# A change to a kernel

A Trainium2 kernel in raw Bass. Each change is traced through the code before it is run; then its result is given, and at the end why.

## The inputs

From the reference program:

~~~python
D_MODEL = 1024
BATCH = 1
SEQ = 512
DEPTH = 2
N_MEM = 256
BLOCK_Q = 128
MIX_WIDTH = D_MODEL
MEM_WIDTH = D_MODEL // 4
MAIN_WIDTH = MIX_WIDTH - MEM_WIDTH
MEM_HEADS = 4
MEM_DIM = MEM_WIDTH // MEM_HEADS
MLA_V = 64
MLA_HEADS = MAIN_WIDTH // MLA_V
MLA_NOPE = 64
MLA_ROPE = 32
MLA_QK = MLA_NOPE + MLA_ROPE
Q_LORA = 384
KV_LORA = 256
ROPE_THETA = 10000.0
MAX_POS_OFFSET = 4096
FOX_DIM = 64
FOX_HEADS = MAIN_WIDTH // FOX_DIM
EPS = 1e-6
N_A = (DEPTH + 1) // 2
N_B = DEPTH // 2
A_IN = Q_LORA + KV_LORA + MLA_ROPE + MEM_WIDTH + MIX_WIDTH
B_IN = 3 * MAIN_WIDTH + FOX_HEADS + MEM_WIDTH + MIX_WIDTH
CHUNK = 64
HGRN_BLOCK = 16
SB_BLOCK = 128
N_EVEN = (DEPTH + 1) // 2
N_ODD = DEPTH // 2
A_HEADS = 4
A_DK = 128
A_DV = 128
A_QK = A_HEADS * A_DK
A_V = A_HEADS * A_DV
B_HEADS = 4
B_HD = 128
B_WIDTH = B_HEADS * B_HD
P_EVEN = 2 * A_QK + 2 * A_V + 3 * B_WIDTH
MIX_EVEN = A_V + B_WIDTH
C_HEADS = 8
C_DQK = 64
C_DV = 128
C_QK = C_HEADS * C_DQK
C_V = C_HEADS * C_DV
def setup_inputs(seed=0):
    out = dict(first_inputs(seed))
    for name, value in second_inputs(seed + 1).items():
        if name != "x":
            out[name + "_2"] = value
    return out
def setup_inputs(seed=0):
    import zlib
    import numpy as np
    out = dict(_drawn_inputs(seed))
    spreads = {}
    factors = {'norm_pre': 2.839,
     'norm_post': 4.898,
     'mem_norm': 8.0,
     'q_norm_a': 6.825,
     'kv_norm_a': 4.431,
     'ada_b_2': 2.892,
     'norm_mix_g_2': 8.0,
     'norm_ffn_g_2': 8.0,
     'hgrn_norm_g_2': 8.0,
     'odd_conv_b_2': 64.0,
     'odd_norm_g_2': 64.0,
     'ffn_conv_b_2': 21.402,
     'final_g_2': 8.195,
     'odd_conv_w_2': 5.505}
    for name, (base, spread) in spreads.items():
        noise = np.random.default_rng([zlib.crc32(name.encode()), seed]).standard_normal(out[name].shape)
        drawn = base * np.exp(spread * noise) if base else spread * noise
        out[name] = jnp.asarray(drawn.astype(out[name].dtype))
    for name, factor in factors.items():
        out[name] = (out[name] * factor).astype(out[name].dtype)
    return out
~~~

## The kernel

This version passes the check below. Parts that the changes do not touch are left out, as marked.

~~~python
from contextlib import ExitStack
import numpy as np
import concourse.bass as bass
from concourse import mybir
P = 128
S = 512
NB = S // P
D = 1024
KT = D // P
M = 256
DEPTH = 2
EPS = 1e-6
HEADS = 12
MEM_HEADS = 4
Q_LORA, KV_LORA, ROPE, NOPE = 384, 256, 32, 64
MLA_SCALE = float(NOPE + ROPE) ** -0.5
HD = 64
# ... lines 18 to 23 left out
GROUP = 32
RING = 3
SPLIT = 2
# ... lines 27 to 42 left out
WIDE = [S - P * j for j in range(NB)]
OFF = [0, 512, 896, 1152]
# ... lines 45 to 89 left out
    before = np.where(t <= s, -1e30, 0.0).astype(np.float32)
# ... lines 91 to 97 left out
    def add(chunks, behind=()):
# ... lines 99 to 156 left out
def keys(h, i):
    return (i + 1) * P if h < HEADS else M
def column(h, i):
    return keys(h, 0) if i == 1 else 0
# ... lines 161 to 164 left out
        self.eng, self.seen = eng, {}
# ... lines 166 to 169 left out
class Chain:
    def __init__(self, eng, sem):
        self.eng, self.sem, self.n = eng, sem, 0
    def step(self, ins):
        ins.then_inc(self.sem, 1)
# ... lines 175 to 177 left out
    def link(self, ins):
        self.step(ins)
        self.settle()
def two_block_kernel(nc, a, out):
# ... lines 182 to 185 left out
    with ExitStack() as ctx:
        def sb(name, shape, dt=F32):
# ... lines 188 to 196 left out
        identb = sb("identb", [P, P], BF16)
        causal = sb("causal", [P, P], BF16)
        not_before = sb("not_before", [P, P], BF16)
        vecs = sb("vecs", [P, VEC_TILES * P])
        cs = sb("cs", [P, KT])
# ... lines 202 to 204 left out
        sq = sb("sq", [P, 2, S])
# ... lines 206 to 210 left out
        nmx = sb("nmx", [P, 2, NB])
# ... lines 212 to 247 left out
        rt, qr = at("rt", 48, 4, S), at("qr", 106, HEADS * ROPE // P, S)
        qf, kf = at("qf", 0, HEADS, S), at("kf", 24, HEADS, S)
        v1 = at("v1", 48, NB, MAIN)
        gate = at("gate", 60, KT, S)
        qm = at("qm", 76, 2, S)
        probs = at("probs", 80, 2, PACK)
        probsT = at("probsT", 90, TURNED, TURN)
# ... lines 255 to 261 stand in the diff
        qb, kb, vb = (at(n, 48 + 8 * i, 4, S) for i, n in enumerate(("qb", "kb", "vb")))
        xe = pair("xe", 72, 88, KT, S)
        tmp_e = at("tmp_e", 104, 2, S)
        pb = at("pb", 104, HG_HEADS, S)
        hx = [at("hx0", 112, HG_HEADS, S), at("hx1", 32, HG_HEADS, S)]
# ... lines 267 to 300 left out
        emptied = {"act": sem("emptied_by_act"), "dve": sem("emptied_by_dve"),
# ... lines 302 to 310 left out
        nmx_ready, rinv_ready, probs_ready = sem("neg_max_ready"), sem("inverse_sum_ready"), sem("probs_ready")
# ... lines 312 to 341 left out
        def wait_emptied(eng, key):
            _, owner, nth, _ = tiles[index[key]]
            eng.wait_ge(emptied[owner], nth + 1)
# ... lines 345 to 355 left out
        def _(eng):
# ... lines 357 to 359 left out
            def free(n):
                _, who, nth, _ = tiles[n]
                if who in emptied:
                    pe.wait_ge(emptied[who], nth + 1)
# ... lines 364 to 387 left out
            def side(key, owner, last):
                if last is None:
                    pe.wait_ge(ssq_taken, counts["hn"])
                else:
                    wait_emptied(pe, last)
# ... lines 393 to 400 left out
            def done(ins):
                ins.then_inc(filled, 1)
# ... lines 403 to 414 left out
            def chunk_done(m, part=None):
                released[m] = (filled, len(tiles)) if part is None else (w_part, part)
            def ada_sums(lag):
                while counts["sum"] + 2 <= counts["ada"] - lag:
                    j = counts["sum"]
                    pe.wait_ge(ada_done, j + 2)
                    if j:
                        pe.wait_ge(ada_kept, j // 2)
                    for n in range(2):
                        src = acc[:, (j + n) % ACC, :].rearrange("p (h g c) -> p g h c", h=2, g=NB)
                        for g in range(NB):
                            mm = eng.matmul(mod_bank[g * GROUP:(g + 1) * GROUP, SUMS * n:SUMS * (n + 1)], ones[:, 0:GROUP],
                                            src[:, g], start=True, stop=True, skip_group_check=True)
                    mm.then_inc(ada_summed, 2)
                    counts["sum"] += 2
# ... lines 430 to 435 left out
            def features(key, owner, ws, cols, xs, kts, ready, n=S):
                b = bank(key, owner)
                for k in range(kts):
                    pe.wait_ge(xl_ready, SPLIT_AT[ready] + k + 1)
                    mm = three(b[0:cols.stop - cols.start, 0:n], ws, cols, xs, k, slice(0, n), k == 0, k == kts - 1)
                done(mm)
# ... lines 442 to 453 left out
            def norm_spread(last_use, groups=NB):
# ... lines 455 to 466 left out
                for g in range(groups):
                    pick = ident[0:rows, g * GROUP:g * GROUP + 1].to_broadcast([rows, P])
                    mm = eng.matmul(b[:, g * P:(g + 1) * P], pick, var[0:rows, k % 2, :], start=(g == 0), stop=(g == groups - 1),
                                    skip_group_check=True)
                done(mm)
                counts["spread"] += 1
            def ssq(t, total):
# ... lines 474 to 478 left out
                group_sums(sq[:, i % 2, :], range(NB), t == 0, t == total - 1).then_inc(sq_used, 1)
# ... lines 480 to 539 left out
            for k in range(4):
# ... lines 541 to 544 left out
                group_sums(sq[:, i % 2, 0:M], range(2), k == 0, False)
                group_sums(sq[:, i % 2, M:2 * M], range(2), False, k == 3).then_inc(sq_used, 1)
                counts["sq"] += 1
# ... lines 548 to 586 left out
            for c in range(2):
                m, ws = chunk("in_a.cq")
                wide([("cq", 2 * c + t) for t in range(2)], "act", ws, xa, KT, "x_a")
                chunk_done(m)
                if c == 0:
                    turn_keys()
                ada_sums(1)
            m, ws = chunk("in_a.kr")
            features(("cq", 4), "act", ws, slice(0, P), xa, KT, "x_a")
            for t in range(2):
                ssq(t, 3)
            features(("kr",), "act", ws, slice(P - NOPE, P + ROPE), xa, KT, "x_a")
            chunk_done(m)
            ssq(2, 3)
            ada_sums(1)
            m, ws = chunk("in_a.qm")
            features(("in_a.qm", 0), "act", ws, slice(0, P), xa, KT, "x_a")
# ... lines 604 to 606 left out
            features(("in_a.qm", 1), "act", ws, slice(P, 2 * P), xa, KT, "x_a")
            chunk_done(m)
            norm_spread((cq_normed, 5))
            ada_sums(1)
# ... lines 611 to 615 left out
            for j in range(3):
                features(("qr", j), "act", ws, slice(j * P, (j + 1) * P), cqs, 3, "cq")
            chunk_done(m)
            h = 0
            for pairs in (3, 3):
                m, ws = chunk("q_nope")
                for j in range(pairs):
                    features(("q", h), "act", ws, slice(j * P, (j + 1) * P), cqs, 3, "cq")
# ... lines 624 to 627 left out
                        done(eng.matmul(b[:, :], rot4, qr[:, h // 2 - 1, :], start=True, stop=True))
                chunk_done(m)
            m, ws = chunk("kv_up")
            for t in range(6):
# ... lines 632 to 643 stand in the diff
                        wait_emptied(pe, ("kT", DEPTH - 1))
                    for g, blocks in enumerate(BLOCKS):
                        b = bank(("s", l, h, g), "act")
                        for i in blocks:
# ... lines 648 to 657 stand in the diff
                                mm = eng.matmul(b[:, at_col:at_col + n], qm[rows, g_ // 2, i * P:(i + 1) * P],
                                                km[rows, l, g_ // 2, :], start=first, stop=last,
                                                skip_group_check=True)
                        done(mm)
                def transposes(h):
                    par = h % 2
                    for g, blocks in enumerate(BLOCKS):
                        b = bank(("t", l, h, g), "dve" if g == 2 else "act")
                        if g < 2:
                            pe.wait_ge(probs_ready, (l * 16 + h) * (NB - 1) + blocks[-1] + 1)
                        else:
                            pe.wait_ge(last_ready, l * 16 + h + 1)
                        for i in blocks:
                            for j in range(keys(h, i) // P):
                                src = packed(h, i) + j * P
                                to = column(h, i) + j * P
                                t = eng.transpose(b[:, to:to + P], probs[:, par, src:src + P], ident)
                        done(t)
                def apply(pair, part):
# ... lines 677 to 690 left out
                    nk = NB if heads[0] < HEADS else 2
                    for j in applied(pair, part):
                        first = j * P if heads[0] < HEADS else 0
                        for h in heads:
                            o = ssq_bank[HD * (h % 2):HD * (h % 2) + HD, first:S]
                            at_col = j * turned(h) + first
                            if h < HEADS:
                                v = v1[:, j, h * HD:(h + 1) * HD]
                            else:
                                v = vm[:, l, j, (h - HEADS) * HD:(h - HEADS + 1) * HD]
                            mm = eng.matmul(o, v, probsT[:, h % TURNED, at_col:at_col + S - first], start=(j == 0),
# ... lines 702 to 706 left out
                def outputs(c, m, ws, ts, ks):
                    for k in ks:
                        pe.wait_ge(xl_ready, SPLIT_AT[ready] + k + 1)
                        for t in ts:
# ... lines 711 to 713 left out
                                       k == KT - 1)
                            if k == KT - 1:
                                opened_at(places[c, t], (stage, 2 * c + t), "act")
                                tile_chunk[-1] = m
# ... lines 718 to 723 stand in the diff
                        warm(1, aside=True)
                    if h >= 1:
                        transposes(h - 1)
                apply(6, 1)
                first = chunk(stage)
                outputs(0, *first, range(2), range(5))
                transposes(15)
                outputs(0, *first, range(2), range(5, 7))
# ... lines 732 to 735 left out
                outputs(0, *first, range(2), range(7, KT))
                chunk_done(first[0])
                ada_sums(1)
                outputs(1, *second, range(1), range(6, KT))
                outputs(1, *second, range(1, 2), range(KT))
                chunk_done(second[0])
                ada_sums(1)
# ... lines 743 to 749 stand in the diff
                    m, ws = chunk(stage)
                    if c < 3:
                        wide([(stage, 2 * c + t) for t in range(2)], "act", ws, ys, KT, ready)
                    else:
                        for t in range(2):
                            features((stage, 2 * c + t), "act", ws, slice(t * P, (t + 1) * P), ys, KT, ready)
                    chunk_done(m)
                    ada_sums(1)
# ... lines 758 to 770 left out
            m, ws = chunk("in_b.gate")
            wide([("in_b.gate", t) for t in range(2)], "dve", ws, xb, KT, "x_b", behind=lambda k: ssq(k, KT))
            chunk_done(m)
            m, ws = chunk("in_b.f")
            features(("f",), "dve", ws, slice(0, P), xb, KT, "x_b")
            chunk_done(m)
# ... lines 777 to 780 left out
                            start=True, stop=True))
            ada_sums(1)
            project("in_b.v", 3, "act", "x_b", xb, tok=True, lag=1)
            project("in_b.qm", 1, "dve", "x_b", xb, lag=1)
            project("in_b.gate", 3, "dve", "x_b", xb, lag=1, t=2)
# ... lines 786 to 800 stand in the diff
                project("even." + name, 2, "act", "x_even", xe, lag=1)
            project("even.ia", 2, "act", "x_even", xe, tok=True, lag=1)
            ada_sums(0)
            def level(name, lhs, rhs):
                for h in range(HG_HEADS):
                    b = bank(name + (h,), "dve")
                    for j in range(NB):
                        c = slice(j * P, (j + 1) * P)
                        mm = eng.matmul(b[:, c], lhs[:, h, c], rhs[:, h, c], start=(j == 0), stop=(j == NB - 1),
                                        skip_group_check=True)
# ... lines 811 to 817 left out
            def outer(n):
                pe.wait_ge(hx_ready, n + 1)
                for h in range(HG_HEADS):
# ... lines 821 to 826 left out
                    for i, (keys, at_col, toks) in enumerate(pairs):
                        mm = eng.matmul(b[:, at_col:at_col + toks.stop - toks.start], X[:, h, keys], X[:, h, toks],
                                        start=(i == 0), stop=(i == 1), skip_group_check=True)
# ... lines 830 to 832 left out
            for name in ("qb", "kb"):
                for c in range(2):
                    m, ws = chunk("even." + name)
                    for t in range(2):
                        features(("even." + name, 2 * c + t), "act", ws, slice(t * P, (t + 1) * P), xe, KT, "x_even")
                        if t == 1:
                            chunk_done(m)
# ... lines 840 to 842 left out
            for c in range(2):
                m, ws = chunk("even.vb")
                for blk in range(NB):
                    tokens(("even.vb", c, blk), "act", ws, slice(0, CHUNK), xe, KT, blk, "x_even")
                    if steps and blk % 2:
                        step = steps.pop(0)
                        step[0](*step[1:])
                chunk_done(m)
# ... lines 851 to 855 left out
            def spread(b, columns, h):
                places = b[:, :].rearrange("p (g j r) -> p g j r", j=NB, r=GROUP)
                for j in range(NB):
                    at_col = j * GROUP + h
                    mm = eng.transpose(places[:, :, j, :], columns[:, at_col:at_col + 1].to_broadcast([P, P]), ident)
                return mm
            def recurrent_output(h):
# ... lines 863 to 865 left out
                for j in range(NB):
                    c = slice(j * P, (j + 1) * P)
                    eng.matmul(b[:, c], va[:, j, hs], at_d[:, h, c], start=(j == 0), stop=False, skip_group_check=True)
                eng.matmul(b[:, P:2 * P], va[:, 0, hs], at_1[:, h, 0:P], start=False, stop=False, skip_group_check=True)
                eng.matmul(b[:, 3 * P:S], va[:, 2, hs], at_1[:, h, P:2 * P], start=False, stop=False,
                           skip_group_check=True)
                eng.matmul(b[:, M:S], va[:, 0, hs], at_2[:, h, 0:M], start=False, stop=False, skip_group_check=True)
                done(eng.matmul(b[:, M:S], va[:, 1, hs], at_2[:, h, M:S], start=False, stop=True,
                                skip_group_check=True))
            def stick_scores(h):
                wait_emptied(pe, ("even.kb", 3))
                for j in range(3):
                    zs[j] = bank(("z", h, j), "scores")
                    for i in range(j, NB):
                        nb, c0 = TRI_BANK[i]
                        if nb == j:
                            mm = eng.matmul(zs[j][:, c0:c0 + WIDE[i]], kb[:, h, i * P:(i + 1) * P],
                                            qb[:, h, i * P:S], start=(c0 == 0), stop=(i == NB - 1 or j < 2),
                                            skip_group_check=True)
                    done(mm)
            def stick_later_keys(h):
                pe.wait_ge(soft_masked, h + 1)
                for j in range(NB):
# ... lines 889 to 892 left out
                    mm = eng.matmul(zs[nb][:, c0:c0 + WIDE[j]], nincl, src, start=False, stop=(j == NB - 1),
                                    skip_group_check=True)
# ... lines 895 to 948 left out
            def out_second(stage, parts, xs, ready, last, between=None):
                for c in range(4):
# ... lines 951 to 957 left out
                    for i in range(parts):
# ... lines 959 to 965 left out
                        for k, t in order:
# ... lines 967 to 969 left out
                            for b in bs[t:t + 1]:
                                first, end = k0 + k == 0, (i == parts - 1 and k == kt - 1)
# ... lines 972 to 1020 left out
            def ml_weights(pair):
                for j in range(3):
                    bs = [bank(("qk", 2 * pair + n, j), "dve") for n in range(2)]
                    for i in range(j, NB):
                        nb, c0 = TRI_BANK[i]
                        if nb == j:
                            for n, b in enumerate(bs):
                                rows = slice(64 * n, 64 * n + 64)
                                mm = eng.matmul(b[:, c0:c0 + WIDE[i]], qkc[rows, 4 + pair, i * P:(i + 1) * P],
                                                qkc[rows, pair, i * P:S], start=(c0 == 0), stop=(i == NB - 1 or j < 2),
                                                skip_group_check=True)
# ... lines 1032 to 1107 left out
        def take(eng, key, owner):
            n = index[key]
            assert tiles[n][1] == owner
            eng.wait_ge(filled, n + 1)
            return tiles[n][3]
# ... lines 1113 to 1116 left out
        def transposed(eng, who, l, h, owner):
            for g in (0, 1) if owner == "act" else (2,):
# ... lines 1119 to 1121 left out
                for i in BLOCKS[g]:
# ... lines 1123 to 1126 left out
                    dst = rows.rearrange("p (j n) -> p j n", j=nk)[:, :, skip * P:(skip + 1) * P]
                    ins = eng.activation(dst, src, ACT.Copy) if owner == "act" else eng.tensor_copy(dst, src)
                ins.then_inc(emptied[owner], 1)
        @block.sync
        def _(eng):
# ... lines 1132 to 1135 left out
            for n, (name, src, kt, cols) in enumerate(plan):
# ... lines 1137 to 1141 left out
                dst = ring[:, n % RING, 0:kt * cols].rearrange("p (t n) -> p t n", t=kt)
# ... lines 1143 to 1147 left out
                eng.dma_start(dst, src).then_inc(landed[n % RING], 16)
# ... lines 1149 to 1155 left out
        def _(eng):
# ... lines 1157 to 1162 left out
            eng.dma_start(bf[0:HEADS, 0:1], a["b_f"].rearrange("a h -> h a")).then_inc(loaded_p, 16)
# ... lines 1164 to 1182 left out
            def empty(key, out, func=ACT.Copy, part=None, owner="act", **kw):
                split_weights(tile_chunk[index[key]] + 2)
                b = take(act, key, owner)
                eng.activation(out, b[:, :] if part is None else b[part], func, **kw).then_inc(emptied[owner], 1)
            def high(src, dst, sem_in=None, value=0):
                if sem_in is not None:
                    act.wait_ge(sem_in, value)
                eng.activation(dst, src, ACT.Copy).then_inc(xh_ready, 1)
# ... lines 1191 to 1194 left out
            def square(src, t=None):
# ... lines 1196 to 1198 left out
                eng.activation(sq[:, i % 2, :], src, ACT.Square).then_inc(sq_ready, 1)
# ... lines 1200 to 1214 left out
            def load_exponentials():
                chain.link(eng.activation(early[:, :], ones[:, 0:1], ACT.Exp))
            act.wait_ge(loaded_c, 16)
            load_roots()
            def split_memory(n, dst):
                act.wait_ge(landed[n % RING], landing[n])
                eng.activation(dst, ring[:, n % RING, :], ACT.Copy).then_inc(mem_high, 1)
# ... lines 1222 to 1224 left out
            def empty_memory(key, out):
                b = take(act, key, "act")
                eng.activation(out, b[:, :].rearrange("p (l n) -> p l n", l=DEPTH), ACT.Copy).then_inc(emptied["act"], 1)
# ... lines 1228 to 1253 left out
            for t in range(5):
                dst = cq[:, t, :] if t < 3 else ckv[:, t - 3, :]
                empty(("cq", t), dst)
# ... lines 1257 to 1279 left out
            eng.activation(cs[:, :], vecs[:, 0:KT], ACT.Silu).then_inc(cs_ready, 1)
# ... lines 1281 to 1284 left out
                empty(("qr", j), qr[:, j, :])
            for name, dst in (("q", qf), ("k", kf)):
                for h in range(0, HEADS, 2):
                    split_weights(tile_chunk[index[(name, h)]] + 2)
                    b = take(act, (name, h), "act")
                    eng.activation(dst[0:NOPE, h, :], b[0:NOPE, :], ACT.Copy)
                    eng.activation(dst[0:NOPE, h + 1, :], b[NOPE:P, :], ACT.Copy).then_inc(emptied["act"], 1)
            act.wait_ge(rope_done, HEADS)
            for c in range(2):
                for blk in range(NB):
                    empty(("v", c, blk), v1[:, blk, 384 * c:384 * (c + 1)], part=(slice(0, P), slice(0, 384)))
                if c == 0:
                    load_exponentials()
            def attention(l):
                split_weights(mark[f"att{l}"] + 2)
# ... lines 1300 to 1306 stand in the diff
                            if h >= 2:
                                peek(act, ("t", l, h - 2, 2))
                            for i in blocks:
                                n, c, po = keys(h, i), column(h, i), packed(h, i)
                                ins = eng.activation(probs[:, par, po:po + n], b[:, c:c + n], ACT.Exp,
                                                     bias=nmx[:, par, i:i + 1], scale=scale,
                                                     accum_out=rsum[:, par, i:i + 1])
                            ins.then_inc(emptied["act"], 1)
                    if 1 <= h < 16:
                        transposed(eng, act, l, h - 1, "act")
                    for t in EARLY.get(h, ()):
                        wait_emptied(act, ("o", l, t))
                        high(gate[:, t, :], ys[0][:, t, :])
                    if h == 16:
                        transposed(eng, act, l, h - 1, "act")
            attention(0)
            def out_first(l):
                stage = ("out_a", "out_b")[l]
                wait_emptied(act, ("o", l, KT - 1))
                high(gate[:, KT - 1, :], ys[0][:, KT - 1, :])
                load_roots()
                for t in range(KT):
                    split_weights(tile_chunk[index[(stage, t)]] + (3 if t == 1 else 2))
                    b = take(act, (stage, t), "act")
                    square(b[:, :], t)
                    eng.activation(o1[:, t, :], b[:, :], ACT.Copy, scale=vec("norm_post", KT * l + t)
                                   ).then_inc(emptied["act"], 1)
                split_weights(tile_chunk[index[(stage, KT - 1)]] + 3)
                root()
                for t in range(KT):
# ... lines 1337 to 1340 left out
                    if l == 0:
                        eng.activation(xb[0][:, t, :], x[:, t, :], ACT.Copy, scale=vec("norm_pre", KT + t)
                                       ).then_inc(xh_ready, 1)
                    square(x[:, t, :])
                if l == 0:
                    split_weights(tile_chunk[index[("in_b.gate", 0)]] + 3)
                root()
            out_first(0)
            def log_of(z, rows, sem_out):
                chain.link(eng.activation(rows, z, ACT.Abs))
                chain.link(eng.activation(rows, rows, ACT.Exp, scale=-1.0))
                eng.activation(rows, rows, ACT.Ln, bias=1.0).then_inc(sem_out, 1)
            split_weights(tile_chunk[index[("in_b.gate", 0)]] + 3)
            b = take(act, ("rs", 5), "act")
            eng.activation(rows_rs, b[:, :], ACT.Copy).then_inc(emptied["act"], 1)
            empty(("token_rs",), token_rs[:, :], part=(slice(0, P), slice(0, NB)))
            def silu(t):
                split_weights(tile_chunk[index[("in_b.gate", t)]] + 2)
                wait_emptied(act, ("in_b.gate", t))
# ... lines 1360 to 1365 left out
            eng.activation(frow[0:HEADS, 0, :], frow[0:HEADS, 0, :], ACT.Identity, bias=bf[0:HEADS, 0:1]
                           ).then_inc(f_scaled, 1)
            act.wait_ge(f_scaled, 1)
            log_of(frow[0:HEADS, 0, :], frow[0:HEADS, 1, :], f_log)
            half_bank = (slice(0, P), slice(0, CHUNK))
            wait_emptied(act, ("token_rs",))
            for s in range(3):
                for b in range(NB):
                    empty(("in_b.v", s, b), v1[:, b, CHUNK * s:CHUNK * (s + 1)], part=half_bank,
                          scale=token_rs[:, b:b + 1])
            for t in range(2, KT):
# ... lines 1377 to 1379 left out
                for h in (2 * t - 4, 2 * t - 3):
                    eng.dma_start(qf[HD:HD + 1, h, :], frow[h:h + 1, 3, :]).then_inc(frows_moved, 16)
                    eng.dma_start(kf[HD + 1:HD + 2, h, :], frow[h:h + 1, 4, :]).then_inc(frows_moved, 16)
            load_exponentials()
            for name in ("in_b.q", "in_b.k"):
                for t in range(6):
                    split_weights(tile_chunk[index[(name, t)]] + 2)
            attention(1)
            out_first(1)
            def shift(l, part, tmp, dst):
                act.wait_ge(mod_ready, 1 + 2 * l + part // 3)
                for t in range(KT):
# ... lines 1392 to 1394 left out
                    eng.activation(dst[0][:, t, :], tmp[:, t % 2, :], ACT.Identity, bias=mod[:, col:col + 1]
# ... lines 1396 to 1401 left out
            for t in range(4):
                split_weights(tile_chunk[index[("even.fa", t)]] + 2)
                b = take(act, ("even.fa", t), "act")
                eng.activation(pf[:, t, :], b[:, :], ACT.Sigmoid)
                eng.activation(hk[:, t, :], b[:, :], ACT.Sigmoid, scale=-1.0).then_inc(emptied["act"], 1)
# ... lines 1407 to 1409 left out
            for t in range(4):
                empty(("even.qb", t), qb[:, t, :], scale=float(P) ** -0.5)
# ... lines 1412 to 1416 left out
            def empty_recurrent(h):
                b = take(act, ("ho", h), "act")
                eng.activation(hq[:, h, :], b[:, :], ACT.Square).then_inc(sq_heads, 1)
                eng.activation(hk[:, h, :], b[:, :], ACT.Copy).then_inc(emptied["act"], 1)
# ... lines 1421 to 1520 left out
            for g in range(NB):
                ins = eng.activation(floors[g * GROUP:g * GROUP + 8, :], grow[6][0:8, g * P:(g + 1) * P], ACT.Exp,
                                     scale=-2.0)
            ins.then_inc(floor_rows, 1)
# ... lines 1525 to 1528 left out
            def decay_arguments(h):
# ... lines 1530 to 1533 left out
                for j in range(NB):
                    ins = eng.activation(dec[h % 2][:, OFF[j]:OFF[j] + WIDE[j]], above[:, j * P:S], ACT.Relu,
                                         bias=ngcol[:, j, h:h + 1])
                ins.then_inc(dec_arg, 1)
            def decays(pair):
                for h in (2 * pair, 2 * pair + 1):
                    act.wait_ge(dec_arg, h + 1)
                    eng.activation(dec[h % 2][:], dec[h % 2][:], ACT.Exp, scale=-1.0).then_inc(dec_exp, 1)
# ... lines 1542 to 1559 left out
            def head_square(h):
# ... lines 1561 to 1564 left out
                eng.activation(ho[:, h, :], b[:, :], ACT.Copy).then_inc(emptied["act"], 1)
# ... lines 1566 to 1594 left out
        def _(eng):
# ... lines 1596 to 1607 left out
            def ada_steps(count):
                for _ in range(count):
# ... lines 1610 to 1617 left out
                    for k in range(1, KT):
                        ins = eng.scalar_tensor_tensor(out=s, in0=w[:, k, :], scalar=cs[:, k:k + 1], in1=s,
# ... lines 1620 to 1622 left out
                        else:
                            ins.then_inc(ada_done, 1)
                    used["ada"] += 1
            def add_squares(pair):
                i = used["squares"]
                dve.wait_ge(sq_ready, i + 2)
                if pair == 0:
                    ins = eng.tensor_tensor(sq_sum[:, :], sq[:, i % 2, :], sq[:, (i + 1) % 2, :], ALU.add)
                else:
                    dve.wait_ge(sq_added, used["pairs"])
                    chain.link(eng.tensor_tensor(sq_sum[:, :], sq_sum[:, :], sq[:, i % 2, :], ALU.add))
                    ins = eng.tensor_tensor(sq_sum[:, :], sq_sum[:, :], sq[:, (i + 1) % 2, :], ALU.add)
                ins.then_inc(sq_added, 1)
                used["pairs"] += 1
                used["squares"] += 2
            def inverse(count, width, groups=NB, squares=None):
# ... lines 1639 to 1641 left out
                dve.wait_ge(sq_used, used["sq"])
# ... lines 1643 to 1665 left out
            def normed(count, width, src, dst, gains, ready, groups=NB, squares=None):
                inverse(count, width, groups, squares)
                scale_by(used["norm"] - 1, src, dst, gains, ready, groups * P)
            def low(src, dst, shift=None):
                used["x"] += 1
                dve.wait_ge(xh_ready, used["x"])
                hi, lo = dst
                hi = hi.bitcast(F32)
                if shift is None:
# ... lines 1675 to 1678 left out
            def lows(src, dst, kts):
                for t in range(kts):
                    low(src[:, t, :], (dst[0][:, t, :], dst[1][:, t, :]))
            def normed_split(gains, tmp, dst, shifts=None, summed=False):
# ... lines 1683 to 1687 left out
                def tail(t):
                    low(tmp[:, t % 2, :], (dst[0][:, t, :], dst[1][:, t, :]), None if shifts is None else shifts[t])
# ... lines 1690 to 1697 left out
            def empty(key, out, part=None):
                b = take(dve, key, "dve")
                eng.tensor_copy(out, b[:, :] if part is None else b[part]).then_inc(emptied["dve"], 1)
# ... lines 1701 to 1749 left out
            eng.tensor_copy(identb[:, :], ident).then_inc(const_ready, 1)
            eng.tensor_copy(causal[:, :], consts[:, C_CAUSAL:C_CAUSAL + P]).then_inc(const_ready, 1)
            inverse(3, Q_LORA)
            inverse(2, KV_LORA)
            scale_by(2, cq, cq, [vec("q_norm_a", t) for t in range(3)], cq_normed)
# ... lines 1755 to 1760 stand in the diff
                eng.tensor_tensor(rt[rows, par, :], b[rows, :], sin[rows, :], ALU.mult).then_inc(emptied["dve"], 1)
                chain.link(eng.tensor_tensor(rt[rows, 2 + par, :], src, cos[rows, :], ALU.mult))
                wait_emptied(dve, key)
            dve.wait_ge(xl_ready, used["x"])
            turned_parts(("krot",), kr[ropes, :], 1, ropes)
            eng.tensor_tensor(kr[ropes, :], rt[ropes, 1, :], rt[ropes, 3, :], ALU.add).then_inc(kr_ready, 1)
            for j in range(3):
                if j == 1:
                    dve.wait_ge(kr_ready, 1)
                if j == 2:
                    dve.wait_ge(rope_done, 4)
                turned_parts(("qrot", j), qr[:, j, :], j % 2, slice(0, P))
                for i in range(P // ROPE):
# ... lines 1774 to 1780 stand in the diff
                        dve.wait_ge(silu_done, KT)
                    else:
                        wait_emptied(dve, ("in_a.gate", KT - 1))
                    eng.tensor_tensor(gate[:, pair, :], b[:, :], gate[:, pair, :], ALU.mult
                                      ).then_inc(emptied["dve"], 1)
                for h in range(16 + 1):
                    par = h % 2
                    if h < 16:
# ... lines 1789 to 1794 stand in the diff
                            chain.settle()
# ... lines 1796 to 1801 stand in the diff
                        po, n = packed(h, NB - 1), keys(h, NB - 1)
                        w = probs[:, par, po:po + n]
                        eng.tensor_scalar(w, w, rinv[:, par, NB - 1:NB], None, ALU.mult).then_inc(last_ready, 1)
                    if h >= 4 and h % 2 == 0:
                        outputs((h - 4) // 2)
                    if 1 <= h < 16:
                        transposed(eng, dve, l, h - 1, "dve")
                    for t in EARLY.get(h, ()):
                        low(gate[:, t, :], (ys[0][:, t, :], ys[1][:, t, :]))
                    if h == 16:
                        transposed(eng, dve, l, h - 1, "dve")
                outputs(KT - 1)
            attention(0)
            def out_first(l):
# ... lines 1816 to 1821 left out
                for t in range(KT + 2 if l == 0 else KT + 1):
                    if t < KT:
                        eng.tensor_tensor(o1[:, t, :], o1[:, t, :], rs[:, :], ALU.mult).then_inc(post_scaled, 1)
                    if l == 0 and t >= 2:
                        used["x"] += 1
                        dve.wait_ge(xh_ready, used["x"])
                        eng.scalar_tensor_tensor(out=xb[1][:, t - 2, :], in0=x[:, t - 2, :], scalar=vec("norm_pre", KT + t - 2),
                                                 in1=xb[0][:, t - 2, :].bitcast(F32), op0=ALU.mult, op1=ALU.subtract
# ... lines 1830 to 1836 left out
            def scaled_rows(key, dst, part=slice(0, P), scale=None):
                b = tiles[index[key]][3][part, :]
                if scale is None:
                    return eng.tensor_tensor(dst, b, rows_rs[part, :], ALU.mult)
                return eng.scalar_tensor_tensor(out=dst, in0=b, scalar=scale, in1=rows_rs[part, :], op0=ALU.mult, op1=ALU.mult)
            def empty_scaled(key, dst, part=slice(0, P)):
                take(dve, key, "dve")
                scaled_rows(key, dst, part).then_inc(emptied["dve"], 1)
            wait_emptied(dve, ("rs", 5))
            for t in range(2):
                empty_scaled(("in_b.gate", t), gate[:, t, :])
            empty_scaled(("f",), frow[0:HEADS, 0, :], slice(0, HEADS))
# ... lines 1849 to 1853 left out
            fr = [frow[0:HEADS, n, :] for n in range(6)]
# ... lines 1855 to 1857 left out
            eng.tensor_scalar(fr[4], fr[3], -1.0, None, ALU.mult).then_inc(frows_ready, 1)
            ada_steps(3)
            for t in range(2):
                empty_scaled(("in_b.qm", t), qm[:, t, :])
            for t in range(2, KT):
# ... lines 1863 to 1878 stand in the diff
                cols = slice(24 * n, 24 * n + 24)
                keep_sums(ADA_UNTIL[n])
                dve.wait_ge(ada_kept, ADA_UNTIL[n] // 2)
                chain.link(eng.tensor_tensor(mod[:, cols], mod[:, cols], vecs[:, P + 24 * n:P + 24 * n + 24], ALU.add))
# ... lines 1883 to 1888 left out
            def modulated(j, l, part, tmp, dst):
                c = 48 * l + 8 * part
                normed_split([gmod[:, j, t:t + 1] for t in range(KT)], tmp, dst,
# ... lines 1892 to 1903 left out
            def masked(key, n, last=None):
                for h in range(HG_HEADS):
                    if last is not None:
                        wait_emptied(dve, last + (h,))
                    b = take(dve, key + (h,), "dve")
                    mk = masks[:, n * P:(n + 1) * P].unsqueeze(1).to_broadcast([P, NB, P])
                    eng.copy_predicated(at_d[:, h, :].rearrange("p (b t) -> p b t", b=NB), mk,
                                        b[:, :].rearrange("p (b t) -> p b t", b=NB)).then_inc(emptied["dve"], 1)
# ... lines 1912 to 1954 left out
            def head_variances():
                b = take(dve, ("hs",), "dve")
                chain.link(eng.transpose(b[:, P:2 * P], b[:, 0:P]))
                u = heads_of(hrs, HG_HEADS)
                eng.tensor_scalar(u, heads_of(b[:, P:2 * P], HG_HEADS), 1.0 / P, EPS, ALU.mult, ALU.add
                                  ).then_inc(emptied["dve"], 1)
                wait_emptied(dve, ("hs",))
                eng.reciprocal(u, u).then_inc(hg_var, 1)
            def head_norm(h):
                b = take(dve, ("hr", h), "dve")
                eng.scalar_tensor_tensor(out=hk[:, h, :], in0=b[:, :], scalar=vec("hgrn_norm_g_2", h),
                                         in1=hk[:, h, :], op0=ALU.mult, op1=ALU.mult).then_inc(emptied["dve"], 1)
# ... lines 1967 to 1970 left out
            def softplus(h):
# ... lines 1972 to 1974 left out
                for j in range(3):
# ... lines 1976 to 1979 left out
                    ins = eng.scalar_tensor_tensor(out=soft[:, c], in0=b[:, 0:n], scalar=0.0, in1=lnb[:, c],
                                                   op0=ALU.max, op1=ALU.add)
                ins.then_inc(soft_ready, 1)
# ... lines 1983 to 1993 left out
            def out_second(stage, l, part, summed=True, steps=()):
                for t in range(KT):
# ... lines 1996 to 1998 left out
                    eng.scalar_tensor_tensor(out=x[:, t, :], in0=b[:, :], scalar=mod[:, col:col + 1],
                                             in1=x[:, t, :], op0=ALU.mult, op1=ALU.add).then_inc(emptied["dve"], 1)
# ... lines 2001 to 2005 left out
            def ffn(l):
# ... lines 2007 to 2020 left out
                for part, (lo, hi) in enumerate(FFN_PARTS):
                    for t0 in range(lo, hi + 1, 2):
# ... lines 2023 to 2032 left out
                        if t0 < hi:
                            for t in (t0, t0 + 1):
# ... lines 2035 to 2037 left out
                                eng.tensor_tensor(prod[:, t % 2, :], b[:, :], gel[t % 2][:], ALU.mult
                                                  ).then_inc(emptied["dve"], 1)
# ... lines 2040 to 2056 left out
            for t in range(KT):
# ... lines 2058 to 2061 left out
                for k in range(1, 4):
                    ins = eng.scalar_tensor_tensor(out=u, in0=qk_raw[:, t, k:k + S], scalar=wcol(k, t), in1=u,
# ... lines 2064 to 2066 left out
                    else:
                        ins.then_inc(qk_conv, 1)
# ... lines 2069 to 2071 left out
            eng.tensor_scalar(ngcol.rearrange("p a b -> p (a b)"), b[:, 0:NB * ML_HEADS], -1.0, None, ALU.mult
                              ).then_inc(emptied["dve"], 1)
# ... lines 2074 to 2077 left out
            for pair in range(ML_HEADS // 2):
                dve.wait_ge(dec_masked, 2 * pair + 2)
                for j in range(3):
                    for h in (2 * pair, 2 * pair + 1):
# ... lines 2082 to 2085 left out
                        eng.scalar_tensor_tensor(out=W[:, c], in0=b[:, 0:n], scalar=64.0 ** -0.5, in1=W[:, c],
                                                 op0=ALU.mult, op1=ALU.mult).then_inc(emptied["dve"], 1)
# ... lines 2088 to 2114 left out
        def _(eng):
# ... lines 2116 to 2141 left out
            def low_piece(m, i):
# ... lines 2143 to 2146 left out
                ins = eng.tensor_tensor(wl[:, m % SPLIT, cols], ring[:, n % RING, cols],
                                        wh[:, m % SPLIT, cols].bitcast(F32), ALU.subtract)
                if i == PIECES - 1:
                    ins.then_inc(wl_ready, 1)
                    low_done[0] += 1
            def attention(l):
                low_weights(mark[f"att{l}"] + 1)
                for h in range(16):
                    par = h % 2
                    pool.wait_ge(rinv_ready, l * 16 + h + 1)
                    for i in range(NB - 1):
                        w = probs[:, par, packed(h, i):packed(h, i) + keys(h, i)]
                        eng.tensor_scalar(w, w, rinv[:, par, i:i + 1], None, ALU.mult).then_inc(probs_ready, 1)
                    if h < PIECES:
                        low_piece(mark[f"att{l}"] + 1, h)
# ... lines 2162 to 2167 left out
            pool.wait_ge(xl_ready, SPLIT_AT["x_b"] + KT)
# ... lines 2169 to 2189 left out
            def triangle(v, op, last):
                for j in range(NB):
                    d = v[:, OFF[j]:OFF[j] + P]
                    ins = eng.affine_select(out=d, in_=d, compare_op=op, fill=0.0, base=0, pattern=[[1, P]],
                                            channel_multiplier=-1)
                ins.then_inc(last, 1)
# ... lines 2196 to 2201 left out
            def zero_pads(first):
                pool.wait_ge(scaled, first)
                for n in range(2):
                    ins = eng.memset(a_raw[n][:, 0:2], 0.0)
                ins.then_inc(pads, 1)
# ... lines 2207 to 2255 left out
~~~

## The check

Each version is built for the chip and then run in the instruction-level simulator with its race detector on. The run must end, and the outputs must be finite and agree with the reference within bounds. A version can fail by a data race, a semaphore race, a deadlock, NaN or inf, wrong values, a read of memory that it has not written, or a refusal by the build. The simulator fills memory that was never written with NaN and refuses most reads of bytes that still belong to an earlier tile.

## Change 1, to the kernel above

~~~diff
--- before.py
+++ after.py
@@ -255,7 +255,7 @@
         o1 = at("o1", 0, KT, S)
         ys = pair("ys", 16, 32, KT, S)
         xb = pair("xb", 80, 96, KT, S)
-        rows_rs = sq[:, 0, :]
+        rows_rs, key_mask = sq[:, 0, :], sq[:, 1, :]
         frow = at("frow", 24, 6, S)
         hq, hk, pf, va = (at(n, 8 * i, 4, S) for i, n in enumerate(("hq", "hk", "pf", "va")))
         y2 = at("y2", 32, KT, S)
@@ -632,12 +632,16 @@
                 features(("k", 2 * t), "act", ws, slice(t * P, (t + 1) * P), ckvs, 2, "ckv")
             chunk_done(m)
             m, ws = chunk("kv_up")
-            for c in range(2):
-                for blk in range(NB):
+            v_tiles = [(c, blk) for c in range(2) for blk in range(NB)]
+            def value_tiles(cs):
+                for c, blk in cs:
                     tokens(("v", c, blk), "act", ws, slice(384 * c, 384 * (c + 1)), ckvs, 2, blk, "ckv")
-            chunk_done(m)
+            def last_values():
+                value_tiles(v_tiles[5:])
+                chunk_done(m)
+            value_tiles(v_tiles[:5])
             mark["att0"] = len(released)
-            def attention(l):
+            def attention(l, projected_last):
                 def scores(h):
                     if h == HEADS:
                         wait_emptied(pe, (("in_a.qm", "in_b.qm")[l], 1))
@@ -648,10 +652,8 @@
                             kd, n, at_col = (NOPE + ROPE, HD + 2)[l], keys(h, i), column(h, i)
                             first, last = i == blocks[0], i == blocks[-1]
                             if h < HEADS:
-                                eng.matmul(b[:, at_col:at_col + n], qf[0:kd, h, i * P:n], kf[0:kd, h, 0:n],
-                                           start=first, stop=False, skip_group_check=True)
-                                mm = eng.matmul(b[:, at_col + i * P:at_col + n], identb[:, :], causal[:, :],
-                                                start=False, stop=last, skip_group_check=True)
+                                mm = eng.matmul(b[:, at_col:at_col + n], qf[0:kd, h, i * P:n], kf[0:kd, h, 0:n],
+                                                start=first, stop=last, skip_group_check=True)
                             else:
                                 g_ = h - HEADS
                                 rows = slice(HD * (g_ % 2), HD * (g_ % 2) + HD)
@@ -718,6 +720,8 @@
                                 done(mm)
                 for h in range(16):
                     scores(h)
+                    if h == 0:
+                        projected_last()
                     if h >= 3:
                         apply((h - 3) // 2, (h - 3) % 2)
                     if h == 1:
@@ -743,7 +747,7 @@
             pe.wait_ge(const_ready, 4)
             pe.wait_ge(kf_ready, 16)
             pe.wait_ge(rope_done, HEADS)
-            attention(0)
+            attention(0, last_values)
             def out_first(l):
                 stage, ready = ("out_a", "out_b")[l], ("y_a", "y_b")[l]
                 for c in range(2, 4):
@@ -786,15 +790,17 @@
             project("in_b.q", 3, "dve", "x_b", xb, lag=1)
             project("in_b.k", 2, "dve", "x_b", xb, lag=1)
             m, ws = chunk("in_b.k")
-            for t in range(2):
-                features(("in_b.k", 4 + t), "dve", ws, slice(t * P, (t + 1) * P), xb, KT, "x_b")
-            chunk_done(m)
-            ada_sums(1)
+            features(("in_b.k", 4), "dve", ws, slice(0, P), xb, KT, "x_b")
+            def last_keys():
+                features(("in_b.k", 5), "dve", ws, slice(P, 2 * P), xb, KT, "x_b")
+                chunk_done(m)
+                ada_sums(1)
             mark["att1"] = len(released)
             for s in range(3):
                 wait_emptied(pe, ("in_b.v", s, NB - 1))
             pe.wait_ge(frows_moved, 16 * 2 * HEADS)
-            attention(1)
+            wait_emptied(pe, ("in_b.k", 0))
+            attention(1, last_keys)
             out_first(1)
             ada_sums(0)
             for name in ("qa", "fa"):
@@ -1300,7 +1306,7 @@
                 for h in range(16 + 1):
                     if h < 16:
                         par = h % 2
-                        scale = (MLA_SCALE, 1.0)[l] if h < HEADS else HD ** -0.5
+                        scale = -1.0 if h < HEADS else HD ** -0.5
                         for g, blocks in enumerate(BLOCKS):
                             b = take(act, ("s", l, h, g), "act")
                             act.wait_ge(nmx_ready, (l * 16 + h) * 3 + g + 1)
@@ -1755,6 +1761,10 @@
             scale_by(3, ckv, ckv, [vec("kv_norm_a", t) for t in range(2)], cq_normed)
             lows(cq, cqs, 3)
             lows(ckv, ckvs, 2)
+            def mask_row():
+                chain.link(eng.memset(key_mask[:, 0:S - P], 0.0))
+                chain.link(eng.tensor_copy(key_mask[:, S - P:S], causal[:, :]))
+            mask_row()
             def turned_parts(key, src, par, rows):
                 b = take(dve, key, "dve")
                 dve.wait_ge(sin_ready, 2)
@@ -1774,7 +1784,7 @@
                     part = slice(i * ROPE, (i + 1) * ROPE)
                     eng.tensor_tensor(qf[ropes, 4 * j + i, :], rt[part, j % 2, :], rt[part, 2 + j % 2, :], ALU.add
                                       ).then_inc(rope_done, 1)
-            def attention(l):
+            def attention(l, keys_last=None):
                 def outputs(pair):
                     b = take(dve, ("o", l, pair), "dve")
                     if l:
@@ -1789,6 +1799,14 @@
                         scale = (MLA_SCALE, 1.0)[l] if h < HEADS else HD ** -0.5
                         for g, blocks in enumerate(BLOCKS):
                             b = peek(dve, ("s", l, h, g))
+                            if h < HEADS:
+                                for i in blocks:
+                                    c, n = column(h, i), keys(h, i)
+                                    ins = eng.tensor_tensor_reduce(
+                                        out=b[:, c:c + n], in0=b[:, c:c + n], in1=key_mask[:, S - n:S], scale=-scale,
+                                        scalar=3e38, op0=ALU.add, op1=ALU.min, accum_out=nmx[:, par, i:i + 1])
+                                ins.then_inc(nmx_ready, 1)
+                                continue
                             for i in blocks:
                                 c = column(h, i)
                                 chain.step(eng.reduce_max(mx[:, par, i:i + 1], b[:, c:c + keys(h, i)], AX_X))
@@ -1796,6 +1814,8 @@
                             group = slice(blocks[0], blocks[-1] + 1)
                             eng.tensor_scalar(nmx[:, par, group], mx[:, par, group], -scale, None, ALU.mult
                                               ).then_inc(nmx_ready, 1)
+                        if h == 0 and keys_last is not None:
+                            keys_last()
                         wait_emptied(dve, ("s", l, h, 2))
                         eng.reciprocal(rinv[:, par, :], rsum[:, par, :]).then_inc(rinv_ready, 1)
                         dve.wait_ge(rinv_ready, l * 16 + h + 1)
@@ -1863,16 +1883,20 @@
                 if t % 2 == 0:
                     ada_steps(1)
                 empty_scaled(("in_b.gate", t), gate[:, t, :])
+            def empty_heads(name, t, dst, scale):
+                take(dve, (name, t), "dve")
+                scaled_rows((name, t), dst[0:HD, 2 * t, :], slice(0, HD), scale)
+                scaled_rows((name, t), dst[0:HD, 2 * t + 1, :], slice(HD, P), scale).then_inc(emptied["dve"], 1)
+            mask_row()
             for name, dst, scale in (("in_b.q", qf, HD ** -0.5), ("in_b.k", kf, 1.0)):
                 if dst is kf:
                     dve.wait_ge(frows_moved, 16 * 2 * HEADS)
                 for t in range(6):
                     if t % 2 == 0:
                         ada_steps(1)
-                    take(dve, (name, t), "dve")
-                    scaled_rows((name, t), dst[0:HD, 2 * t, :], slice(0, HD), scale)
-                    scaled_rows((name, t), dst[0:HD, 2 * t + 1, :], slice(HD, P), scale).then_inc(emptied["dve"], 1)
-            attention(1)
+                    if (name, t) != ("in_b.k", 5):
+                        empty_heads(name, t, dst, scale)
+            attention(1, lambda: empty_heads("in_b.k", 5, kf, 1.0))
             out_first(1)
             def modulation(l, half):
                 n = 2 * l + half
~~~

### Trace

1. The hunks in order.
   - `key_mask = sq[:, 1, :]` names the second half of `sq`.
   - PE, layer 0: the eight `("v", c, blk)` tiles are split five and three. The last three go to `last_values`.
   - PE `scores`: the `identb`/`causal` matmul goes, and `stop=last` moves to the q·k matmul.
   - PE: `projected_last()` runs after `scores(0)`, and `attention(0, last_values)` is the call.
   - PE, layer 1: tile `("in_b.k", 5)` moves to `last_keys`, and `wait_emptied(pe, ("in_b.k", 0))` is added.
   - ACT: the exponent's scale is -1.0 for h < 12.
   - DVE: `mask_row` is added twice. `tensor_tensor_reduce` works in place on the score bank and writes `nmx`. `keys_last()` runs at h = 0, and `empty_heads` is factored out.

2. Does `key_mask` overwrite squares still in use? In layer 0 `mask_row` follows `inverse(2, KV_LORA)`, whose lines hold `dve.wait_ge(sq_used, used["sq"])`, so PE has finished with `sq`. In layer 1 it follows `wait_emptied(dve, ("rs", 5))`, the spread of the last norm, which comes after its sums. `rows_rs` is the other half, columns of index 0. The next ACT `square` comes after `attention`, and ACT has by then waited `nmx_ready` for every head, which the DVE reads precede. No overlap is left.

3. Is the arithmetic the same? For i = 0, n = 128 and the mask slice is `key_mask[:, 384:512]`, the causal block. For i = 3, n = 512: 384 zeros, then the causal block. The old matmul added `causal` at `at_col + i * P`, the same last 128 columns, with query rows on partitions. The output is -scale·(s + mask), its minimum is -scale·max, and ACT computes exp(-out + nmx). That equals the old exponent. Masked entries become large positive and go to 0.

4. Is the in-place operand legal? `out` and `in0` are the fp32 PSUM bank and `in1` is SBUF. The Trainium skill's PSUM page allows VectorE one PSUM tensor input and 4-byte writes. In BLOCKS with two blocks, the second matmul has start=False onto columns whose bits the first one's start cleared, so it overwrites. ACT reads after `nmx_ready`, incremented on the last reduce of the group. This holds.

5. `nmx` reuse: parity h % 2, rewritten at h + 2. Before that, DVE waits `wait_emptied(dve, ("s", l, h, 2))` in each trip. The protection is only as good as that count, so the count has to be checked.

6. The count is `emptied[owner] >= nth + 1`, from `_, owner, nth, _ = tiles[index[key]]`. PE's `free(n)` uses the same field while PE is being traced, so `nth` follows the order in which PE opens tiles of an owner. Call N the number of act-owned tiles before v. Old order: v gets N..N+7, then s(0,g) gets N+8..N+10. New order on PE: `value_tiles(v_tiles[:5])` gives N..N+4, `scores(0)` gives ("s",0,0,0..2) = N+5, N+6, N+7, then `last_values` gives v5, v6, v7 = N+8, N+9, N+10.

7. Does ACT empty in that order? Its printed lines are `for c in range(2): for blk in range(NB): empty(("v", c, blk), ...)` with `load_exponentials()` at c = 0, then `attention(0)`. No hunk touches them. ACT thus empties v0..v7 and only afterwards takes ("s", 0, 0, 0). After v5, v6 and v7 the semaphore stands at N+6, N+7 and N+8.

8. Does this deadlock? ACT's `take` for v5 waits `filled` for v5's own index, which lies behind the three score tiles. PE fills those without needing ACT to empty any of them first: the bank reuse waits name older tiles. DVE needs only `filled`. On the printed lines the run goes on.

9. What does the wrong count release? `wait_emptied(dve, ("s", 0, 0, 2))` asks for N+8. ACT reaches N+8 by emptying v7, before any exponential of head 0. DVE then runs `eng.reciprocal(rinv[:, 0, :], rsum[:, 0, :])`, while ACT has yet to write `rsum` through `accum_out`. Nothing else orders these: ACT waits only `nmx_ready`, and the reciprocal needs no later signal from ACT. `rinv_ready` then lets GpSimd multiply `probs` while ACT is writing them.

10. On PE, `scores(1)` takes banks whose previous tiles are among the recent ones. If a ring slot held ("s",0,0,0), `free` asks for N+6, which v5's emptying reaches, so a matmul may write a bank that DVE still rewrites or ACT has yet to read. The ring's length is on left-out lines, but step 9 does not depend on it. By the Trainium skill's PSUM page such same-bank accesses are errors the chip does not arbitrate.

11. Do the counts later repair themselves? After ACT empties s(0,0..2) the count is N+11, matching again at the next act tile. The fault is confined to the first head of layer 0, yet it occurs on every schedule.

12. Layer 1: ("in_b.k", 5) is dve-owned while the s tiles are act-owned. DVE empties k5 after the head 0 reduces and before any dve-owned t tile, the order in which PE opens them. It writes heads 10 and 11 of `kf`; PE reads head 10 only much later. That swap of owners' order does not arise here.

13. Weighing: the mask rewrite is sound. The value tiles moved behind head 0's scores on PE only, so the emptied increments of v5, v6 and v7 stand for head 0's three score tiles. DVE's read of `rsum` and ACT's write of it are unordered. The read could also be named as one of unwritten bytes, since head 0 is that half's first use, but the pair of unordered accesses is the fault itself. The forecast is a data race.

Verdict before the run: it fails with a data race (chance of passing: 8 in 100).

### Result

The version failed with a data race.

~~~text
PsumBankConflict: PSUM bank conflict (core 0): PE WRITE(bank0) and the earlier DVE WRITE(bank0) both use PSUM bank 0, partitions 0-31, and nothing orders them: the earlier instruction is DVE instruction #116 and engine PE is only synchronized with DVE instructions through #113.
Prior Instruction I-12817 : DVE TENSOR_TENSOR_REDUCE_ADD_MIN out=[dt.float32@bank0_set+128:[[512, 128], [1, 256]], dt.float32@nmx_set+1:[[8, 128], [1, 1]]] in=[dt.float32@bank0_set+128:[[512, 128], [1, 256]], dt.float32@sq_set+768:[[1024, 128], [1, 256]], 300000000000000000000000000000000000000, -0.10206207261596575] isa_opcode=174 verify=True op_name=TENSOR_TENSOR_REDUCE_ADD_MIN rd1_en=True subdim=0 shape=CustomDveShape.TTSS imm2=0.0 row=1 perf_max=0 stateful=False 
Current Instruction I-1095 :  PE Matmult wait:S[emptied_by_act]>=43 out=[dt.float32@bank0_set:[[512, 128], [1, 128]]] in=[dt.float32@kf_80_set+512:[[6144, 96], [1, 128]], dt.float32@qf_79_set+512:[[6144, 96], [1, 128]]] start_tensor_calc=True stop_tensor_calc=False tile_size=(128, 128) tile_position=(0, 0) 
~~~

## Trying a fix

Step 10 found it, on the miscount of steps 6 and 7: I-1095 is head 1's first score matmul, its `emptied_by_act>=43` is N+6, met by v5, and bank0 is still rewritten by head 0's I-12817. ACT must empty in PE's order.

~~~diff
--- before.py
+++ after.py
@@ -1297,9 +1297,11 @@
                     eng.activation(dst[0:NOPE, h + 1, :], b[NOPE:P, :], ACT.Copy).then_inc(emptied["act"], 1)
             act.wait_ge(rope_done, HEADS)
-            for c in range(2):
-                for blk in range(NB):
-                    empty(("v", c, blk), v1[:, blk, 384 * c:384 * (c + 1)], part=(slice(0, P), slice(0, 384)))
-                if c == 0:
-                    load_exponentials()
+            def empty_value(c, blk):
+                empty(("v", c, blk), v1[:, blk, 384 * c:384 * (c + 1)], part=(slice(0, P), slice(0, 384)))
+            for blk in range(NB):
+                empty_value(0, blk)
+            load_exponentials()
+            empty_value(1, 0)
+            peek(act, ("v", 1, NB - 1))
             def attention(l):
                 split_weights(mark[f"att{l}"] + 2)
@@ -1319,4 +1321,7 @@
                                                      accum_out=rsum[:, par, i:i + 1])
                             ins.then_inc(emptied["act"], 1)
+                    if l == 0 and h == 0:
+                        for blk in range(1, NB):
+                            empty_value(1, blk)
                     if 1 <= h < 16:
                         transposed(eng, act, l, h - 1, "act")
~~~

ACT now empties v0 to v4, head 0's three score tiles, then v5 to v7, so every count names its own tile. The `peek` makes head 0's exponentials wait until PE has finished the last value tile, in case `probs` shares bytes with `ckvs`. The likely bank distance of six makes v5 to v7 need only v2 to v4, so no deadlock is expected. Left-out weight bookkeeping around `mark` is the main remaining risk. Chance of passing: 80 in 100.

The patched version passed the check.

The run confirms that reordering ACT's emptying closes the reported conflict; the patched version was not run on a chip. The three value tiles stay behind head 0's scores on PE. The `peek` is not needed for this fault: it guards against an overlap guessed from left-out lines, and keeps an order that change 1 already had, since ACT there took v7 before head 0's first exponential. The bank distance of six and the weight bookkeeping also rest on left-out lines; the passing run, not the printed code, shows that neither stops the kernel.

## Why change 1 failed

A counting semaphore carries no tile name, so `nth + 1` protects a tile when its owner empties in PE's opening order. Before the change PE and ACT both went through v0 to v7 and then head 0's score tiles, so the counts agreed. A chip is exposed too: by the Trainium skill's PSUM page, two engines in one bank and quadrant at the same time raise `PSUM_COLLISION` and can lose data.

The trace in hindsight. Steps 6 and 7 decided it: PE's numbering against ACT's emptying order. That the message's 43 is N+6 puts N at 37, a value read back from the message, because the lines that fix N are left out. Step 10 described the reported pair but left it conditional on the bank ring; the message settles that `scores(1)` reuses bank0. The trace put step 9's `rsum` read first. The same cause makes that read unordered, but the simulator stopped at the PSUM pair. In the patched version the counts N+6 and N+8 come from ("s",0,0,0) and ("s",0,0,2), which closes both. Step 8's bank waits rested on left-out lines. Step 12's "only much later" has a firmer order: in layer 1, `transposes(0)` waits on `probs_ready`, which follows `rinv_ready` and so DVE's work in `keys_last`, and PE reaches heads 10 and 11 after it.

To carry over. When tiles are reordered on the engine that opens them, and release is a per-owner counting semaphore, check that the owner empties them in the new order; otherwise, unless something else orders the accesses, a count can release a bank, or data that the same wait guards, while a reader or writer still needs it.
